# A change to a kernel

A Trainium2 kernel in Tile for eight cores. Each change is traced through the code before it is run; then its result is given, and at the end why.

## The inputs

From the reference program:

~~~python
D_MODEL = 1024
BATCH = 1
SEQ = 1024
DEPTH = 1
D_MIX = D_MODEL
CONV_WIDTH = D_MIX // 2
CONV_K = 3
ATTN_HEADS = 8
HEAD_DIM = 64
ATTN_WIDTH = ATTN_HEADS * HEAD_DIM
IDX_HEADS = 8
IDX_DIM = 64
TOPK_MAX = 256
Q_BLOCK = 128
GROUP_DIM = 64
N_GROUPS = D_MIX // GROUP_DIM
NORM_EPS = 1e-6
NEG_INF = -1e30
IN_SPLIT_SIZES = (CONV_WIDTH, CONV_WIDTH, CONV_WIDTH, CONV_WIDTH,
                  ATTN_WIDTH, ATTN_WIDTH, ATTN_WIDTH, ATTN_WIDTH,
                  IDX_HEADS * IDX_DIM, IDX_DIM, IDX_HEADS)
IN_COLS = sum(IN_SPLIT_SIZES)
kernel_name = "hybrid_shortconv_dsa_alibi_adaln"
_drawn_inputs = setup_float32
def setup_float32(seed: int = 0) -> dict:
    key = jax.random.key(0)
    ks = jax.random.split(key, 12)
    f32 = jnp.float32
    x = jax.random.normal(ks[0], (BATCH, SEQ, D_MODEL), f32)
    c = jax.random.normal(ks[1], (BATCH, D_MODEL), f32)
    w_ada = jax.random.normal(ks[2], (DEPTH, D_MODEL, 3 * D_MODEL), f32) * (0.5 * D_MODEL ** -0.5)
    b_ada = jax.random.normal(ks[3], (DEPTH, 3 * D_MODEL), f32) * 0.02
    w_in = jax.random.normal(ks[4], (DEPTH, D_MODEL, IN_COLS), f32) * (D_MODEL ** -0.5)
    conv_w = jax.random.normal(ks[5], (DEPTH, CONV_K, CONV_WIDTH), f32) * (CONV_K ** -0.5)
    conv_b = jax.random.normal(ks[6], (DEPTH, CONV_WIDTH), f32) * 0.02
    idx_k_gain = 1.0 + 0.02 * jax.random.normal(ks[7], (DEPTH, IDX_DIM), f32)
    idx_k_bias = 0.02 * jax.random.normal(ks[8], (DEPTH, IDX_DIM), f32)
    mix_norm_gain = 1.0 + 0.02 * jax.random.normal(ks[9], (DEPTH, D_MIX), f32)
    w_out = jax.random.normal(ks[10], (DEPTH, D_MIX, D_MODEL), f32) * (D_MIX ** -0.5)
    final_gain = 1.0 + 0.02 * jax.random.normal(ks[11], (D_MODEL,), f32)
    return {"x": x, "c": c, "w_ada": w_ada, "b_ada": b_ada, "w_in": w_in,
            "conv_w": conv_w, "conv_b": conv_b, "idx_k_gain": idx_k_gain,
            "idx_k_bias": idx_k_bias, "mix_norm_gain": mix_norm_gain,
            "w_out": w_out, "final_gain": final_gain}
def setup_float32(seed=0):
    import zlib
    import numpy as np
    out = dict(_drawn_inputs(seed))
    spreads = {}
    factors = {'conv_b': 8.0,
     'idx_k_gain': 4.777,
     'idx_k_bias': 5.523,
     'mix_norm_gain': 8.0,
     'final_gain': 2.824}
    for name, (base, spread) in spreads.items():
        noise = np.random.default_rng([zlib.crc32(name.encode()), seed]).standard_normal(out[name].shape)
        drawn = base * np.exp(spread * noise) if base else spread * noise
        out[name] = __import__('jax').numpy.asarray(drawn.astype(out[name].dtype))
    for name, factor in factors.items():
        out[name] = (out[name] * factor).astype(out[name].dtype)
    return out
def setup_inputs():
    return {k: jnp.asarray(v).astype(jnp.bfloat16) for k, v in setup_float32(0).items()}
~~~

## The kernel

This version passes the check below.

~~~python
from contextlib import ExitStack
import numpy as np
from statistics import NormalDist
import ml_dtypes
from concourse import bass, mybir
from concourse.kernels.custom_comms.mesh import tile_mesh_allgather_device
A = mybir.AluOpType
F = mybir.ActivationFunctionType
BF = mybir.dt.bfloat16
F32 = mybir.dt.float32
X = mybir.AxisListType.X
SH = ("core_a", "core_b", "hbm")
NB = ml_dtypes.bfloat16
WIN = 16
K = 256
TG = K - WIN / 2 - 0.5
SECANT_AT = (1, 4)
STEPS = [0.9, 0.7, 0.7, 0.7, 0.7, 0.7]
NIT = len(STEPS) + 1
def input_shard_spec():
    return {
        "w_ada": (None, None, SH),
        "b_ada": (None, SH),
        "conv_w": (None, None, SH),
        "conv_b": (None, SH),
    }
def _consts():
    i = np.arange(128)
    j, t = i // 16, i % 16
    mats = [np.eye(128, dtype=np.float32)]
    for d in (1, 2):
        same = np.zeros((128, 128), np.float32)
        prev = np.zeros((128, 128), np.float32)
        wrap = np.zeros((128, 128), np.float32)
        for p in range(128):
            if t[p] >= d:
                same[p - d, p] = 1
            else:
                tt = t[p] - d + 16
                prev[16 * j[p] + tt, p] = 1
                if j[p] > 0:
                    wrap[16 * (j[p] - 1) + tt, p] = 1
        mats += [same, prev, wrap]
    mats = np.stack(mats, 1).astype(NB)
    slopes = np.array([2.0 ** -(h + 1) for h in range(8)])
    s = np.arange(1024)
    kaug = np.zeros((4, 8, 1024), np.float32)
    kaug[0] = slopes[:, None] * (s // 8 * 8)
    kaug[1] = slopes[:, None] * (s % 8)
    kaug[2:] = 1.0
    caus = np.zeros((8, 128, 1024), np.float32)
    qaug = np.zeros((8, 4, 8, 128), np.float32)
    NS = 8 + WIN + 1
    scal = np.zeros((8, 128, NS), np.float32)
    for r in range(8):
        q = 128 * j + 16 * r + t
        caus[r] = np.where(s[None] <= q[:, None], 0.0, -1e30)
        caus[r, 0:64, 512:] = 0.0
        qaug[r, 0:2] = 1.0
        qaug[r, 2] = -slopes[:, None] * (q // 8 * 8)
        qaug[r, 3] = -slopes[:, None] * (q % 8)
        for p in range(128):
            n = q[p] + 1.0
            z = NormalDist().inv_cdf(1 - TG / n) if n > TG + 1 else -2.2
            z = min(max(z, -2.2), 2.5)
            act = q[p] >= K
            scal[r, p, 0] = z if act else 0.0
            scal[r, p, 1] = 1.0 / (n * NormalDist().pdf(z))
            scal[r, p, 2] = 0.0 if act else -1e20
            scal[r, p, 3] = min(n, K)
            scal[r, p, 8:] = -999.0
            if act:
                scal[r, p, 9:] = K - np.arange(1, WIN + 1) - TG
            else:
                scal[r, p, 8] = n - TG
    return mats, kaug.astype(NB), caus.astype(NB), qaug.astype(NB), scal
def kernel(tc, ins, outs):
    nc = tc.nc
    G = [list(range(8))]
    V, P, C, PE, SY = nc.vector, nc.gpsimd, nc.scalar, nc.tensor, nc.sync
    mats_n, kaug_n, caus_n, qaug_n, scal_n = _consts()
    NS = scal_n.shape[-1]
    mats_d = nc.inline_tensor(mats_n, name="cmats")
    kaug_d = nc.inline_tensor(kaug_n, name="ckaug")
    caus_d = nc.inline_tensor(caus_n, name="ccaus")
    qaug_d = nc.inline_tensor(qaug_n, name="cqaug")
    scal_d = nc.inline_tensor(scal_n, name="cscal")
    x, c, w_ada, b_ada, w_in = ins["x"], ins["c"], ins["w_ada"], ins["b_ada"], ins["w_in"]
    pid = nc.partition_id()
    def after(ins_, dep, sync=True):
        cls = mybir.DependencyClass.Sync if sync else mybir.DependencyClass.NoSync
        tc.add_manual_dep(ins_.ins, dep.ins.name, mybir.DependencyInfo(cls, mybir.DependencyReason.DATA), reason="order")
    with tc.sbuf_pool(name="sb", bufs=1) as sb, tc.sbuf_pool(name="wk", bufs=4) as wk, \
            tc.psum_pool(name="ps", bufs=6) as psp, tc.psum_pool(name="pp", bufs=2) as ppp, \
            ExitStack() as stack, \
            tc.manual_schedule(engines={mybir.EngineType.DVE, mybir.EngineType.Pool, mybir.EngineType.PE, mybir.EngineType.Activation}):
        T = lambda shape, dt, name, tag=None: sb.tile(shape, dt, name=name, tag=tag or name)
        PS = lambda name, shape=[128, 512], dt=F32: psp.tile(shape, dt, name=name, tag="s")
        PO = lambda name, shape=[128, 512], dt=F32: ppp.tile(shape, dt, name=name, tag="o")
        stg = T([11, 128], BF, "stg")
        SY.dma_start(out=stg[0:8], in_=c[0].rearrange("(k p) -> k p", p=128))
        mats = T([128, 7, 128], BF, "mats")
        SY.dma_start(out=mats[:, 0], in_=mats_d[:, 0])
        SY.dma_start(out=stg[8:11], in_=b_ada[0].rearrange("(k p) -> k p", p=128))
        wada = T([128, 8, 384], BF, "wada")
        wav = w_ada[0].rearrange("(k p) n -> p k n", p=128)
        SY.dma_start(out=wada[:, 0:5], in_=wav[:, 0:5])
        SY.dma_start(out=wada[:, 5:8], in_=wav[:, 5:8])
        xo = T([128, 1024], BF, "xo")
        xv = x[0].rearrange("(j r t) d -> j r t d", j=8, r=8)
        SY.dma_start(out=xo[:], in_=xv[:, bass.ds(pid, 1)])
        widx = T([128, 8, 584], BF, "widx")
        wiv = w_in[0].rearrange("(k p) n -> p k n", p=128)[:, :, 4096:4680]
        SY.dma_start(out=widx[:, :, 512:584], in_=wiv[:, :, 512:584])
        SY.dma_start(out=widx[:, 0:4, 0:512], in_=wiv[:, 0:4, 0:512])
        wtail = SY.dma_start(out=widx[:, 4:8, 0:512], in_=wiv[:, 4:8, 0:512])
        stg2 = T([2, 128], BF, "stg2")
        for n, nm in enumerate(("idx_k_gain", "idx_k_bias")):
            SY.dma_start(out=stg2[n:n + 1].rearrange("o (a b) -> o a b", a=2), in_=ins[nm][0:1, :].unsqueeze(1).broadcast_to([1, 2, 64]))
        scal = T([128, NS], F32, "scal")
        SY.dma_start(out=scal[:], in_=scal_d[bass.ds(pid, 1)].rearrange("o p f -> (o p) f"))
        wcol = T([128, 8, 8, 64], BF, "wcol")
        order = [4, 5, 6, 7, 0, 1, 2, 3]
        wv = w_in[0].rearrange("(k p) n -> p k n", p=128)[:, :, 0:4096].rearrange("p k (g r c) -> p k g r c", g=8, r=8)
        def load_w(n):
            return SY.dma_start(out=wcol[:, :, n], in_=wv[:, :, order[n], bass.ds(pid, 1)].rearrange("p k o c -> p k (o c)"))
        load_w(0), load_w(1)
        caus = T([128, 1024], BF, "caus")
        SY.dma_start(out=caus[:], in_=caus_d[bass.ds(pid, 1)].rearrange("o p f -> (o p) f"))
        ident = mats[:, 0]
        wrm = T([128, 512], BF, "wrm")
        P.memset(wrm[:], 0.0)
        ones = T([128, 128], BF, "ones")
        P.memset(ones[:], 1.0)
        nhalf = T([128, 8], F32, "nhalf")
        P.memset(nhalf[:], -0.5)
        phalf = T([128, 1], F32, "phalf")
        P.memset(phalf[:], 0.5)
        S = T([128, 1024], F32, "S")
        P.memset(S[0:64, 512:1024], -1e30)
        vst = T([128, 8, 65], BF, "vst")
        P.memset(vst[:, :, 64:65], 1.0)
        tm = T([128, WIN + 1], F32, "tm")
        P.memset(tm[:, 0:1], -1e29)
        Pt = T([128, 8, 8, 128], BF, "Pt")
        md = T([128, 8, 3], F32, "md")
        kia = T([128, 8, 2, 128], BF, "kia")
        halls = [T([128, 8, 4, 128], BF, f"hall{q}") for q in range(2)]
        kall = T([68, 8, 1024], BF, "kall")
        qall = T([68, 8, 128], BF, "qall")
        vall = T([128, 8, 8, 65], BF, "vall")
        yrc = T([128, 8, 64], BF, "yrc")
        yra = T([64, 8, 128], BF, "yra")
        cc = stack.enter_context(tc.collective(replica_groups=G, sems=9, shared_outs=[
            md[:], kia[:], halls[0][:], halls[1][:], kall[:], qall[:], vall[:], yra[:], yrc[:]]))
        nsem = iter(cc.sems)
        def gather(dst, src):
            sem = next(nsem)
            inc = cc.remote_dma_broadcast_einops(dst, src, remote_sem=sem, repeat="R p f -> S p R f")
            return lambda: cc.wait_inc(sem, inc, acquire=[dst])
        def alltoall(dst, src):
            sem = next(nsem)
            inc = cc.remote_dma_broadcast_einops(dst, src, remote_sem=sem, rearrange="R p S f -> S p R f")
            return lambda: cc.wait_inc(sem, inc, acquire=[dst])
        def warm(n, rhs, lhs=None):
            d = PS("wrmp")
            for i in range(n):
                PE.matmul(d[:], ones[:] if lhs is None else lhs, rhs, start=True, stop=True)
        for j in range(1, 8):
            P.memset(Pt[:, j, :, 0:16 * j], 0.0)
        warm(4, wrm[:])
        pt = PS("pt", [128, 11], BF)
        PE.transpose(pt[:], stg[:], ident[0:11, 0:11])
        th8 = T([128, 8], F32, "th8")
        C.activation(out=th8[:], in_=pt[:, 0:8], func=F.Tanh, scale=0.5)
        ca32 = T([128, 8], F32, "ca32")
        V.scalar_tensor_tensor(out=ca32[:], in0=th8[:], scalar=1.0, in1=pt[:, 0:8], op0=A.add, op1=A.mult)
        ca = T([128, 8, 2], BF, "ca")
        V.tensor_copy(out=ca[:, :, 0], in_=ca32[:])
        V.tensor_tensor(out=ca[:, :, 1], in0=ca32[:], in1=ca[:, :, 0], op=A.subtract)
        bT = T([128, 3], F32, "bT")
        V.tensor_copy(out=bT[:], in_=pt[:, 8:11])
        idf = T([128, 128], F32, "idf")
        P.tensor_copy(out=idf[:], in_=ident)
        sq = T([128, 1024], BF, "sq")
        st1 = T([128, 8], F32, "st1")
        C.activation(out=sq[:, 0:512], in_=xo[:, 0:512], func=F.Square, accum_out=st1[:, 0:1])
        V.scalar_tensor_tensor(out=sq[:, 512:1024], in0=xo[:, 512:1024], scalar=1.0, in1=xo[:, 512:1024], op0=A.mult, op1=A.mult, accum_out=st1[:, 6:7])
        warm(4, wrm[:], ident)
        pm = PS("pm", [128, 3, 2])
        for g in range(3):
            for k in range(8):
                PE.matmul(pm[:, g], wada[:, k, 128 * g:128 * g + 128], ca[:, k], start=(k == 0), stop=(k == 7))
        mod = T([128, 3], F32, "mod")
        V.scalar_tensor_tensor(out=bT[:], in0=pm[:, :, 0], scalar=0.5, in1=bT[:], op0=A.mult, op1=A.add)
        modi = V.scalar_tensor_tensor(out=mod[:], in0=pm[:, :, 1], scalar=0.5, in1=bT[:], op0=A.mult, op1=A.add)
        after(wtail, modi)
        gather(md[:], mod[:])()
        mdv = md[:].rearrange("p a b -> p (a b)")
        warm(3, xo[:, 0:512])
        def rstd_of(dst, src, inv_n, w, E=V):
            E.tensor_scalar(out=dst, in0=src, scalar1=inv_n, scalar2=1e-6, op0=A.mult, op1=A.add)
            P.tensor_tensor(out=dst, in0=dst, in1=nhalf[:, 0:w], op=A.pow)
        V.tensor_tensor(out=st1[:, 0:1], in0=st1[:, 0:1], in1=st1[:, 6:7], op=A.add)
        rstd_of(st1[:, 1:2], st1[:, 0:1], 1.0 / 1024, 1)
        rd = T([128, 2, 128], BF, "rd")
        V.tensor_scalar(out=rd[:, 0], in0=ident, scalar1=st1[:, 1:2], scalar2=None, op0=A.mult)
        V.scalar_tensor_tensor(out=rd[:, 1], in0=ident, scalar=st1[:, 1:2], in1=rd[:, 0], op0=A.mult, op1=A.subtract)
        sc1 = T([128, 8], F32, "sc1")
        hhi = T([128, 8, 128], BF, "hhi")
        hlo = T([128, 8, 128], BF, "hlo")
        h32 = T([128, 8, 128], F32, "h32")
        pxs = []
        for kk in range(2):
            for nm in ("pxA", "pxV"):
                px = PS(nm, [128, 4, 128])
                pxs.append(px)
                for k in range(4):
                    for u in range(2):
                        PE.matmul(px[:, k], xo[:, 512 * kk + 128 * k:512 * kk + 128 * k + 128], rd[:, u], start=(u == 0), stop=(u == 1))
        pt2 = PS("pt2", [128, 2], BF)
        PE.transpose(pt2[:], stg2[:], ident[0:2, 0:2])
        stT = T([128, 2], F32, "stT")
        C.copy(out=stT[:], in_=pt2[:])
        V.tensor_scalar(out=sc1[:], in0=mdv[:, 8:16], scalar1=1.0, scalar2=None, op0=A.add)
        for k in range(8):
            pxA, pxV = pxs[2 * (k // 4)], pxs[2 * (k // 4) + 1]
            C.activation(out=hhi[:, k], in_=pxA[:, k % 4], func=F.Identity, scale=sc1[:, k:k + 1], bias=mdv[:, k:k + 1])
            V.tensor_scalar(out=h32[:, k], in0=pxV[:, k % 4], scalar1=sc1[:, k:k + 1], scalar2=mdv[:, k:k + 1], op0=A.mult, op1=A.add)
            if k % 2:
                (V if k == 7 else P).tensor_tensor(out=hlo[:, k - 1:k + 1], in0=h32[:, k - 1:k + 1], in1=hhi[:, k - 1:k + 1], op=A.subtract)
            if k == 3:
                hw0 = gather(halls[0][:].rearrange("p r k i -> p r (k i)"), hhi[:, 0:4].rearrange("p k i -> p (k i)"))
        pkw = PS("pkw", [128, 72])
        pqi = PS("pqi")
        for k in range(8):
            PE.matmul(pkw[:], hhi[:, k], widx[:, k, 512:584], start=(k == 0), stop=False)
            PE.matmul(pqi[:], hhi[:, k], widx[:, k, 0:512], start=(k == 0), stop=False)
        for k in range(8):
            PE.matmul(pkw[:], hlo[:, k], widx[:, k, 512:584], start=False, stop=(k == 7))
        for k in range(8):
            PE.matmul(pqi[:], hlo[:, k], widx[:, k, 0:512], start=False, stop=(k == 7))
        bn = T([128, 6], F32, "bn")
        mvv = T([128, 4], F32, "mvv")
        V.bn_stats(out=bn[:], in_=pkw[:, 0:64])
        V.bn_aggr(out=mvv[:, 0:2], in_=bn[:])
        rstd_of(mvv[:, 2:3], mvv[:, 1:2], 1.0, 1)
        wsg = T([128, 8], F32, "wsg")
        wab = T([128, 8], F32, "wab")
        V.tensor_scalar(out=wsg[:], in0=pkw[:, 64:72], scalar1=0.0, scalar2=2.0, op0=A.is_ge, op1=A.mult)
        V.tensor_scalar(out=wsg[:], in0=wsg[:], scalar1=-1.0, scalar2=None, op0=A.add)
        V.tensor_tensor(out=wab[:], in0=pkw[:, 64:72], in1=wsg[:], op=A.mult)
        kn = T([128, 2, 64], F32, "kn")
        V.tensor_scalar(out=kn[:], in0=pkw[:, 0:64].unsqueeze(1).broadcast_to([128, 2, 64]), scalar1=mvv[:, 0:1], scalar2=mvv[:, 2:3], op0=A.subtract, op1=A.mult)
        pkA = PS("pkA")
        pkV = PS("pkV")
        for pk in (pkA, pkV):
            PE.transpose(pk[:, 0:128], kn[:].rearrange("p a b -> p (a b)"), idf[:])
        kim = T([128, 2, 128], BF, "kim")
        k32 = T([128, 128], F32, "k32")
        C.activation(out=kim[:, 0], in_=pkA[:, 0:128], func=F.Identity, scale=stT[:, 0:1], bias=stT[:, 1:2])
        V.tensor_scalar(out=k32[:], in0=pkV[:, 0:128], scalar1=stT[:, 0:1], scalar2=stT[:, 1:2], op0=A.mult, op1=A.add)
        kimi = V.tensor_tensor(out=kim[:, 1], in0=k32[:], in1=kim[:, 0], op=A.subtract)
        kw_ = gather(kia[:].rearrange("p r u i -> p r (u i)"), kim[:].rearrange("p u i -> p (u i)"))
        hw1 = gather(halls[1][:].rearrange("p r k i -> p r (k i)"), hhi[:, 4:8].rearrange("p k i -> p (k i)"))
        kw_()
        hw0()
        hw1()
        hown = lambda k: halls[k // 4][:, :, k % 4]
        lw = load_w(2)
        after(lw, kimi)
        for n in (3, 5, 6, 4, 7):
            load_w(n)
        SY.dma_start(out=mats[:, 1:7], in_=mats_d[:, 1:7])
        cw = T([128, 4, 64], BF, "cw")
        SY.dma_start(out=cw[:, 0:3].rearrange("p a b -> p (a b)"), in_=ins["conv_w"][:].rearrange("o k c -> o (k c)").broadcast_to([128, 192]))
        gca = T([128, 64], BF, "gca")
        gcv = T([128, 1], BF, "gcv")
        mg = ins["mix_norm_gain"]
        SY.dma_start(out=gca[:], in_=mg[0:1, bass.ds(pid * 64, 64)].broadcast_to([128, 64]))
        SY.dma_start(out=gcv[64:128], in_=mg[0, bass.ds(pid * 64 + 512, 64)].unsqueeze(1))
        SY.dma_start(out=cw[:, 3], in_=ins["conv_b"][0:1, :].broadcast_to([128, 64]))
        SY.dma_start(out=kall[64:68], in_=kaug_d[:])
        SY.dma_start(out=qall[64:68], in_=qaug_d[bass.ds(pid, 1)].rearrange("o a h i -> (o a) h i"))
        wsp = T([128, 4], F32, "wsp")
        wap = T([128, 4], F32, "wap")
        qi = T([128, 8, 2, 64], BF, "qi")
        pq3 = pqi[:].rearrange("p (h d) -> p h d", h=8)
        C.copy(out=qi[:, :, 0], in_=pq3)
        v42 = lambda ap: ap.rearrange("p (a b) -> p a b", b=2)
        V.tensor_tensor(out=qi[:, :, 1], in0=pq3, in1=qi[:, :, 0], op=A.subtract)
        for dst, src in ((wsp, wsg), (wap, wab)):
            P.tensor_copy(out=dst[64:128], in_=v42(src[64:128])[:, :, 0])
            P.tensor_copy(out=dst[0:64], in_=v42(src[64:128])[:, :, 1])
        gh = T([128, 8], BF, "gh")
        gl = T([128, 8], BF, "gl")
        P.tensor_copy(out=gh[:], in_=mdv[:, 16:24])
        P.tensor_tensor(out=gl[:], in0=mdv[:, 16:24], in1=gh[:], op=A.subtract)
        gd = T([128, 2, 8, 128], BF, "gd")
        for n, g_ in enumerate((gh, gl)):
            P.tensor_tensor(out=gd[:, n], in0=ident.unsqueeze(1).broadcast_to([128, 8, 128]), in1=g_[:].unsqueeze(2).broadcast_to([128, 8, 128]), op=A.mult)
        pqT = PS("pqT", [128, 8, 128], BF)
        for h in range(8):
            PE.transpose(pqT[:, h], qi[:, h].rearrange("p a b -> p (a b)"), ident)
        qiT = T([128, 8, 128], BF, "qiT")
        qiP = T([128, 4, 2, 64], BF, "qiP")
        V.tensor_copy(out=qiT[:], in_=pqT[:])
        pqT4 = pqT[:].rearrange("p (a b) i -> p a b i", b=2)
        C.copy(out=qiP[:, :, 0], in_=pqT4[:, :, 1, 64:128])
        C.copy(out=qiP[:, :, 1], in_=pqT4[:, :, 0, 64:128])
        warm(4, qi[:, 0:4].rearrange("p a b c -> p (a b c)"))
        Pk = T([128, 512], F32, "Pk")
        acc = T([128, 8], F32, "acc")
        V.memset(acc[:], 0.0)
        kiv = kia[:].rearrange("p r u (j t) -> p u j r t", t=16)
        slo, spk = [caus[:, 0:512]], [caus[:, 512:1024]]
        kT = T([64, 1024], BF, "kT")
        qT = T([64, 8, 128], BF, "qT")
        kTv = kT[:].rearrange("p (j r t) -> p r j t", j=8, r=8)
        pqk = [PO("pqk", [128, 4, 128]) for _ in range(2)]
        qkq = [(half, k) for kk in range(2) for half in range(2) for k in range(4 * kk, 4 * kk + 4)]
        def qk_some(n):
            for half, k in qkq[:n]:
                PE.matmul(pqk[half][:], wcol[:, k, 0:2].rearrange("p a b -> p (a b)"), hown(k)[:, 4 * half:4 * half + 4], start=(k == 0), stop=(k == 7))
            del qkq[:n]
        def lower(h):
            ps = PS("ps")
            for u in range(2):
                PE.matmul(ps[:], qiT[:, h], kiv[:, u, 0:4], start=(u == 0), stop=(u == 1))
            R = wk.tile([128, 512], F32, name="R")
            C.activation(out=R[:], in_=ps[:], func=F.Relu, scale=wab[:, h:h + 1], accum_out=acc[:, h:h + 1])
            V.scalar_tensor_tensor(out=S[:, 0:512], in0=R[:], scalar=wsg[:, h:h + 1], in1=slo[-1], op0=A.mult, op1=A.add)
            slo.append(S[:, 0:512])
        def packed(p):
            ps = PS("ps")
            for u in range(2):
                PE.matmul(ps[:], qiP[:, p].rearrange("p a b -> p (a b)"), kiv[:, u, 4:8], start=(u == 0), stop=(u == 1))
            R = wk.tile([128, 512], F32, name="R")
            C.activation(out=R[:], in_=ps[:], func=F.Relu, scale=wap[:, p:p + 1])
            V.scalar_tensor_tensor(out=Pk[:], in0=R[:], scalar=wsp[:, p:p + 1], in1=spk[-1], op0=A.mult, op1=A.add)
            spk.append(Pk[:])
        sst = T([128, 8], F32, "sst")
        j8 = T([128, 8], F32, "j8")
        XU = T([128, 512], F32, "XU")
        NH = 5
        t0, zsd, inv, sd2 = sst[:, 0:1], sst[:, 1:2], sst[:, 2:3], sst[:, 3:4]
        for p in range(4):
            lower(p)
            qk_some(2)
            packed(p)
            qk_some(2)
        C.copy(out=XU[64:128], in_=Pk[0:64])
        lower(4)
        V.tensor_tensor(out=S[64:128, 512:1024], in0=Pk[64:128], in1=XU[64:128], op=A.add)
        C.copy(out=kTv[:, 0:4], in_=pqk[0][64:128].rearrange("p r (j t) -> p r j t", t=16))
        lower(5)
        V.scalar_tensor_tensor(out=j8[:, 0:NH], in0=acc[:, 0:NH], scalar=1.0, in1=acc[:, 0:NH], op0=A.mult, op1=A.mult, accum_out=sd2)
        V.tensor_scalar(out=sd2, in0=sd2, scalar1=2.14 * 8 / NH / 512 ** 2, scalar2=1e-30, op0=A.mult, op1=A.max)
        P.tensor_tensor(out=sd2, in0=sd2, in1=phalf[:], op=A.pow)
        lower(6)
        C.copy(out=kTv[:, 4:8], in_=pqk[1][64:128].rearrange("p r (j t) -> p r j t", t=16))
        gather(kall[0:64], kT[:])()
        lower(7)
        Sb = T([128, 1024], BF, "Sb")
        V.tensor_tensor(out=zsd, in0=sd2, in1=scal[:, 0:1], op=A.mult)
        V.scalar_tensor_tensor(out=inv, in0=sd2, scalar=STEPS[0], in1=scal[:, 1:2], op0=A.mult, op1=A.mult)
        V.scalar_tensor_tensor(out=j8[:], in0=acc[:], scalar=1.0 / 512, in1=wsg[:], op0=A.mult, op1=A.mult, accum_out=t0)
        V.scalar_tensor_tensor(out=t0, in0=t0, scalar=-1.0, in1=zsd, op0=A.mult, op1=A.subtract)
        C.activation(out=Sb[:, 512:1024], in_=S[:, 512:1024], func=F.Identity, bias=t0)
        V.tensor_scalar(out=Sb[:, 0:512], in0=S[:, 0:512], scalar1=t0, scalar2=None, op0=A.add)
        tk = T([128, 16], F32, "tk")
        c_ = lambda i: tk[:, i:i + 1]
        t = scal[:, 2:3]
        e, ep, cl, a_, b_, m_ = c_(0), c_(1), c_(2), c_(3), c_(4), c_(5)
        jb = T([128, 1024], BF, "jb")
        for it in range(NIT):
            ec = (e, ep)[it % 2]
            eo = (ep, e)[it % 2]
            V.tensor_scalar(out=jb[:], in0=Sb[:], scalar1=t, scalar2=-TG, op0=A.is_ge, op1=A.add, accum_out=ec)
            if it == NIT - 1:
                break
            m = STEPS[it]
            if it in SECANT_AT:
                pmul = STEPS[it - 1]
                V.tensor_tensor(out=a_, in0=eo, in1=ec, op=A.subtract)
                V.tensor_scalar(out=b_, in0=a_, scalar1=a_, scalar2=36.0, op0=A.mult, op1=A.max)
                V.reciprocal(out=b_, in_=b_)
                V.scalar_tensor_tensor(out=m_, in0=eo, scalar=a_, in1=b_, op0=A.mult, op1=A.mult)
                V.tensor_scalar(out=m_, in0=m_, scalar1=0.3 / pmul, scalar2=4.0 / pmul, op0=A.max, op1=A.min)
                V.scalar_tensor_tensor(out=inv, in0=m_, scalar=m, in1=inv, op0=A.mult, op1=A.mult)
            V.scalar_tensor_tensor(out=c_(7), in0=ec, scalar=inv, in1=t, op0=A.mult, op1=A.add)
            t = c_(7)
        tmp = T([128, 1024], F32, "tmp")
        V.scalar_tensor_tensor(out=tmp[:], in0=jb[:], scalar=-2e30, in1=S[:], op0=A.mult, op1=A.add)
        for w in range(0, WIN, 8):
            V.max(out=tm[:, 1 + w:9 + w], in_=tmp[:])
            if w + 8 < WIN:
                V.match_replace(out=tmp[:], in_to_replace=tm[:, 1 + w:9 + w], in_values=tmp[:], imm_value=-2e30)
        dth = c_(8)
        jt = T([128, WIN + 1], F32, "jt")
        V.scalar_tensor_tensor(out=jt[:], in0=scal[:, 8:NS], scalar=ec, in1=tm[:], op0=A.is_equal, op1=A.mult, accum_out=dth)
        mb = T([128, 1024], BF, "mb")
        for half in range(2):
            V.tensor_scalar(out=mb[:, 512 * half:512 * half + 512], in0=S[:, 512 * half:512 * half + 512], scalar1=dth, scalar2=None, op0=A.is_ge)
        gz = T([128, 1], F32, "gz")
        P.tensor_scalar(out=gca[:], in0=gca[:], scalar1=0.5, scalar2=None, op0=A.mult)
        P.tensor_scalar(out=gz[64:128], in0=gcv[64:128], scalar1=0.5, scalar2=None, op0=A.mult)
        for half in range(2):
            C.mul(out=qT[:, 4 * half:4 * half + 4], in_=pqk[half][0:64], mul=0.125)
        alltoall(qall[0:64], qT[:])()
        vT = T([64, 1024], BF, "vT")
        zT = T([128, 8, 128], BF, "zT")
        tT = T([128, 8, 128], BF, "tT")
        nat = lambda ap, half: ap[64:128].rearrange("p r (j t) -> p j r t", t=16)[:, 4 * half:4 * half + 4]
        for half in range(2):
            pvz = PO("pvz")
            for k in range(8):
                hn = halls[k // 4][:].rearrange("p r k (j t) -> p k j r t", t=16)[:, k % 4, 4 * half:4 * half + 4]
                PE.matmul(pvz[:], wcol[:, k, 2:4].rearrange("p a b -> p (a b)"), hn, start=(k == 0), stop=(k == 7))
            C.copy(out=vT[:, 512 * half:512 * half + 512], in_=pvz[0:64])
            zin = pvz[64:128].rearrange("p (j r t) -> p j r t", r=8, t=16)
            C.mul(out=nat(zT[:], half), in_=zin, mul=gz[64:128, 0:1])
            C.activation(out=nat(tT[:], half), in_=zin, func=F.Tanh, scale=0.5)
        prj = T([128, 8, 4, 64], BF, "prj")
        def project(r):
            pp = PS("pp", [128, 256])
            for k in range(8):
                PE.matmul(pp[:], hown(k)[:, r], wcol[:, k, 4:8].rearrange("p a b -> p (a b)"), start=(k == 0), stop=(k == 7))
            C.copy(out=prj[:, r].rearrange("p a b -> p (a b)"), in_=pp[:])
        project(0)
        pv = PS("pv", [128, 8, 64], BF)
        for j in range(8):
            PE.transpose(pv[:, j], vT[:, 128 * j:128 * j + 128], ident[0:64, 0:64])
        vc_ = C.copy(out=vst[:, :, 0:64], in_=pv[:])
        gather(vall[:].rearrange("p h j d -> p h (j d)"), vst[:].rearrange("p j d -> p (j d)"))()
        wout = T([128, 8, 1024], BF, "wout")
        wo = SY.dma_start(out=wout[:], in_=ins["w_out"][0].rearrange("(k p) n -> p k n", p=128))
        after(wo, vc_)
        fg = T([128, 1024], BF, "fg")
        SY.dma_start(out=fg[:], in_=ins["final_gain"][:].unsqueeze(0).broadcast_to([128, 1024]))
        saz = T([64, 8, 128], BF, "saz")
        zz = T([128, 8, 128], BF, "zz")
        P.tensor_tensor(out=zz[64:128], in0=tT[64:128], in1=zT[64:128], op=A.mult)
        P.tensor_tensor(out=saz[:], in0=zz[64:128], in1=zT[64:128], op=A.add)
        alltoall(yra[:], saz[:])()
        u = T([128, 8, 64], BF, "u")
        uw = T([128, 3, 8, 64], BF, "uw")
        th = T([128, 8, 64], BF, "th")
        szc = T([128, 8, 64], BF, "szc")
        zg = T([128, 8, 64], BF, "zg")
        bch = lambda ap: ap.unsqueeze(1).broadcast_to([128, 4, 64])
        def conv_in(q):
            rr = slice(4 * q, 4 * q + 4)
            P.tensor_tensor(out=u[:, rr], in0=prj[:, rr, 1], in1=prj[:, rr, 2], op=A.mult)
            for n in range(3):
                P.tensor_tensor(out=uw[:, n, rr], in0=u[:, rr], in1=bch(cw[:, n]), op=A.mult)
            C.activation(out=th[:, rr], in_=prj[:, rr, 3], func=F.Tanh, scale=0.5)
        def logits(j):
            w = 128 - 16 * j
            for b in range(2):
                lg = PS("lg")
                for h in range(4):
                    PE.matmul(lg[:, h * w:h * w + w], kall[:, 4 * b + h, 128 * j:128 * j + 128], qall[:, 4 * b + h, 16 * j:128], start=True, stop=True)
                C.activation(out=Pt[:, j, 4 * b:4 * b + 4, 16 * j:128], in_=lg[:, 0:4 * w].rearrange("p (h w) -> p h w", h=4), func=F.Exp)
        project(1)
        project(2)
        logits(0)
        project(3)
        logits(1)
        conv_in(0)
        project(4)
        logits(2)
        project(5)
        logits(3)
        project(6)
        logits(4)
        project(7)
        conv_in(1)
        for j in range(5, 8):
            logits(j)
        for q in range(2):
            rr = slice(4 * q, 4 * q + 4)
            P.tensor_tensor(out=zg[:, rr], in0=prj[:, rr, 3], in1=bch(gca[:]), op=A.mult)
            P.tensor_tensor(out=szc[:, rr], in0=th[:, rr], in1=zg[:, rr], op=A.mult)
            P.tensor_tensor(out=szc[:, rr], in0=szc[:, rr], in1=zg[:, rr], op=A.add)
        lnj = T([128, 1], F32, "lnj")
        C.activation(out=lnj[:], in_=phalf[:], func=F.Ln)
        mT = T([128, 8, 128], BF, "mT")
        for half in range(2):
            pmT = PS("pmT", [128, 4, 128], BF)
            for j in range(4):
                PE.transpose(pmT[:, j], mb[:, 512 * half + 128 * j:512 * half + 128 * j + 128], ident)
            if half == 0:
                C.copy(out=mT[:, 0:4], in_=pmT[:])
            else:
                V.tensor_copy(out=mT[:, 4:8], in_=pmT[:])
        po = [PO("po", [128, 4, 65]) for _ in range(2)]
        for b in range(2):
            PE.matmul(po[b][:].rearrange("p a b -> p (a b)"), ones[:], wrm[:, 0:260], start=True, stop=False)
        pc = PS("pc", [128, 8, 64])
        def conv_pe():
            PE.matmul(pc[:], ident, uw[:, 2], start=True, stop=False)
            PE.matmul(pc[:], ident, cw[:, 3].unsqueeze(1).broadcast_to([128, 8, 64]), start=False, stop=False)
            for dlt in (1, 2):
                b0 = 1 + 3 * (dlt - 1)
                PE.matmul(pc[:], mats[:, b0], uw[:, 2 - dlt], start=False, stop=False)
                PE.matmul(pc[:, 1:8], mats[:, b0 + 1], uw[:, 2 - dlt, 0:7], start=False, stop=False)
                PE.matmul(pc[:, 0:1], mats[:, b0 + 2], uw[:, 2 - dlt, 7:8], start=False, stop=(dlt == 2))
        for j in range(8):
            V.tensor_tensor(out=Pt[:, j, :, 16 * j:128], in0=Pt[:, j, :, 16 * j:128], in1=mT[:, j, 16 * j:128].unsqueeze(1).broadcast_to([128, 8, 128 - 16 * j]), op=A.mult)
            for h in range(8):
                PE.matmul(po[h // 4][:, h % 4], Pt[:, j, h], vall[:, h, j], start=False, stop=(j == 7 and h % 4 == 3))
            if j == 4:
                conv_pe()
        yc = T([128, 8, 64], F32, "yc")
        V.tensor_tensor(out=yc[:], in0=pc[:], in1=prj[:, :, 0], op=A.mult)
        yq = T([128, 8, 64], F32, "yq")
        gs = T([128, 8], F32, "gs")
        C.activation(out=yq[:], in_=yc[:], func=F.Square)
        o2 = T([128, 8, 64], F32, "o2")
        sm = T([128, 8], F32, "sm")
        go = T([128, 8], F32, "go")
        y2 = T([128, 8, 64], BF, "y2")
        epsb = T([128, 1], F32, "epsb")
        P.memset(epsb[:], 1e-6)
        V.tensor_reduce(out=gs[:], in_=yq[:], axis=X, op=A.add)
        C.activation(out=gs[:], in_=gs[:], func=F.Ln, scale=1.0 / 64, bias=epsb[:])
        C.activation(out=gs[:], in_=gs[:], func=F.Exp, scale=-0.5)
        for b in range(2):
            V.tensor_copy(out=sm[:, 4 * b:4 * b + 4], in_=po[b][:, :, 64])
            C.activation(out=o2[:, 4 * b:4 * b + 4], in_=po[b][:, :, 0:64], func=F.Square)
        V.scalar_tensor_tensor(out=sm[:], in0=sm[:], scalar=64e-6, in1=sm[:], op0=A.mult, op1=A.mult)
        V.tensor_reduce(out=go[:], in_=o2[:], axis=X, op=A.add)
        V.tensor_tensor(out=go[:], in0=go[:], in1=sm[:], op=A.add)
        C.activation(out=go[:], in_=go[:], func=F.Ln, scale=1.0 / 64)
        C.activation(out=go[:], in_=go[:], func=F.Exp, scale=-0.5)
        V.tensor_tensor(out=yc[:], in0=yc[:], in1=gs[:].unsqueeze(2).broadcast_to([128, 8, 64]), op=A.mult)
        V.tensor_tensor(out=szc[:], in0=yc[:], in1=szc[:], op=A.mult)
        alltoall(yrc[:], szc[:])()
        yT = T([128, 8, 128], BF, "yT")
        pw = [PS("pw") for _ in range(2)]
        def proj(k, first, last):
            for half in range(2):
                PE.matmul(pw[half][:], yT[:, k], wout[:, k, 512 * half:512 * half + 512], start=first, stop=last)
        for b in range(2):
            V.tensor_tensor(out=y2[:, 4 * b:4 * b + 4], in0=po[b][:, :, 0:64], in1=go[:, 4 * b:4 * b + 4].unsqueeze(2).broadcast_to([128, 4, 64]), op=A.mult)
            pya = PS("pya", [128, 2, 128], BF)
            for k in range(2):
                PE.transpose(pya[:, k], y2[:, 4 * b + 2 * k:4 * b + 2 * k + 2].rearrange("p a b -> p (a b)"), ident)
            yv = yra[:, 4 * b:4 * b + 4].rearrange("p (k u) i -> p u k i", u=2)
            for uu in range(2):
                V.tensor_tensor(out=yT[64 * uu:64 * uu + 64, 4 + 2 * b:6 + 2 * b], in0=pya[64 * uu:64 * uu + 64], in1=yv[:, uu], op=A.mult)
            for k in range(2):
                proj(4 + 2 * b + k, b == 0 and k == 0, False)
        pyc = PS("pyc", [128, 4, 128], BF)
        for k in range(4):
            PE.transpose(pyc[:, k], yrc[:, 2 * k:2 * k + 2].rearrange("p a b -> p (a b)"), ident)
        C.copy(out=yT[:, 0:2], in_=pyc[:, 0:2])
        C.copy(out=yT[:, 2:4], in_=pyc[:, 2:4])
        gate = T([128, 1024], F32, "gate")
        for half in range(2):
            pg = PS("pg")
            for n in range(2):
                PE.matmul(pg[:], ones[:], gd[:, n, 4 * half:4 * half + 4], start=(n == 0), stop=(n == 1))
            C.copy(out=gate[:, 512 * half:512 * half + 512], in_=pg[:])
        for k in range(4):
            proj(k, False, k == 3)
        xn = T([128, 1024], F32, "xn", "tmp")
        for half in range(2):
            hs = slice(512 * half, 512 * half + 512)
            V.tensor_tensor(out=xn[:, hs], in0=pw[half][:], in1=gate[:, hs], op=A.mult)
            V.tensor_tensor(out=xn[:, hs], in0=xn[:, hs], in1=xo[:, hs], op=A.add)
            C.activation(out=sq[:, hs], in_=xn[:, hs], func=F.Square, accum_out=st1[:, 2 + half:3 + half])
        V.tensor_tensor(out=st1[:, 4:5], in0=st1[:, 2:3], in1=st1[:, 3:4], op=A.add)
        rstd_of(st1[:, 5:6], st1[:, 4:5], 1.0 / 1024, 1)
        om = T([128, 1024], BF, "om")
        V.scalar_tensor_tensor(out=om[:], in0=xn[:], scalar=st1[:, 5:6], in1=fg[:], op0=A.mult, op1=A.mult)
        stack.close()
        oall = T([128, 8, 1024], BF, "oall", "Pt")
        tile_mesh_allgather_device(tc, oall[:], om[:], "R p f -> S p R f", replica_groups=G)
        ov = outs[0][0].rearrange("(j r t) d -> j t r d", j=8, r=8)
        for j in range(8):
            (SY if j % 2 else C).dma_start(out=ov[j], in_=oall[16 * j:16 * j + 16])
~~~

## The check

Each version is built for the chip and then run in the instruction-level simulator with its race detector on. The run must end, and the outputs must be finite and agree with the reference within bounds. A version can fail by a data race, a semaphore race, a deadlock, NaN or inf, wrong values, a read of memory that it has not written, or a refusal by the build. The simulator fills memory that was never written with NaN and refuses most reads of bytes that still belong to an earlier tile. Tile gives a tile its slot at its first write; tiles of one tag take their slots in the order in which the code first writes them, while other ready work may be reordered; a deadlock over slots is found when the kernel is built.

## Change 1, to the kernel above

~~~diff
--- before.py
+++ after.py
@@ -3,7 +3,7 @@
 from statistics import NormalDist
 import ml_dtypes
 from concourse import bass, mybir
-from concourse.kernels.custom_comms.mesh import tile_mesh_allgather_device
+from concourse.replica_groups import get_cc_xor_peer_info
 A = mybir.AluOpType
 F = mybir.ActivationFunctionType
 BF = mybir.dt.bfloat16
@@ -93,7 +93,7 @@
     with tc.sbuf_pool(name="sb", bufs=1) as sb, tc.sbuf_pool(name="wk", bufs=4) as wk, \
             tc.psum_pool(name="ps", bufs=6) as psp, tc.psum_pool(name="pp", bufs=2) as ppp, \
             ExitStack() as stack, \
-            tc.manual_schedule(engines={mybir.EngineType.DVE, mybir.EngineType.Pool, mybir.EngineType.PE, mybir.EngineType.Activation}):
+            tc.manual_schedule(engines={mybir.EngineType.DVE, mybir.EngineType.Pool, mybir.EngineType.SP, mybir.EngineType.PE, mybir.EngineType.Activation}):
         T = lambda shape, dt, name, tag=None: sb.tile(shape, dt, name=name, tag=tag or name)
         PS = lambda name, shape=[128, 512], dt=F32: psp.tile(shape, dt, name=name, tag="s")
         PO = lambda name, shape=[128, 512], dt=F32: ppp.tile(shape, dt, name=name, tag="o")
@@ -197,7 +197,7 @@
         after(wtail, modi)
         gather(md[:], mod[:])()
         mdv = md[:].rearrange("p a b -> p (a b)")
-        warm(3, xo[:, 0:512])
+        warm(9, xo[:, 0:512])
         def rstd_of(dst, src, inv_n, w, E=V):
             E.tensor_scalar(out=dst, in0=src, scalar1=inv_n, scalar2=1e-6, op0=A.mult, op1=A.add)
             P.tensor_tensor(out=dst, in0=dst, in1=nhalf[:, 0:w], op=A.pow)
@@ -218,10 +218,6 @@
                 for k in range(4):
                     for u in range(2):
                         PE.matmul(px[:, k], xo[:, 512 * kk + 128 * k:512 * kk + 128 * k + 128], rd[:, u], start=(u == 0), stop=(u == 1))
-        pt2 = PS("pt2", [128, 2], BF)
-        PE.transpose(pt2[:], stg2[:], ident[0:2, 0:2])
-        stT = T([128, 2], F32, "stT")
-        C.copy(out=stT[:], in_=pt2[:])
         V.tensor_scalar(out=sc1[:], in0=mdv[:, 8:16], scalar1=1.0, scalar2=None, op0=A.add)
         for k in range(8):
             pxA, pxV = pxs[2 * (k // 4)], pxs[2 * (k // 4) + 1]
@@ -240,6 +236,10 @@
             PE.matmul(pkw[:], hlo[:, k], widx[:, k, 512:584], start=False, stop=(k == 7))
         for k in range(8):
             PE.matmul(pqi[:], hlo[:, k], widx[:, k, 0:512], start=False, stop=(k == 7))
+        pt2 = PS("pt2", [128, 2], BF)
+        PE.transpose(pt2[:], stg2[:], ident[0:2, 0:2])
+        stT = T([128, 2], F32, "stT")
+        C.copy(out=stT[:], in_=pt2[:])
         bn = T([128, 6], F32, "bn")
         mvv = T([128, 4], F32, "mvv")
         V.bn_stats(out=bn[:], in_=pkw[:, 0:64])
@@ -308,7 +308,6 @@
         pqT4 = pqT[:].rearrange("p (a b) i -> p a b i", b=2)
         C.copy(out=qiP[:, :, 0], in_=pqT4[:, :, 1, 64:128])
         C.copy(out=qiP[:, :, 1], in_=pqT4[:, :, 0, 64:128])
-        warm(4, qi[:, 0:4].rearrange("p a b c -> p (a b c)"))
         Pk = T([128, 512], F32, "Pk")
         acc = T([128, 8], F32, "acc")
         V.memset(acc[:], 0.0)
@@ -323,12 +322,14 @@
             for half, k in qkq[:n]:
                 PE.matmul(pqk[half][:], wcol[:, k, 0:2].rearrange("p a b -> p (a b)"), hown(k)[:, 4 * half:4 * half + 4], start=(k == 0), stop=(k == 7))
             del qkq[:n]
-        def lower(h):
+        def lower(h, before=None):
             ps = PS("ps")
             for u in range(2):
                 PE.matmul(ps[:], qiT[:, h], kiv[:, u, 0:4], start=(u == 0), stop=(u == 1))
             R = wk.tile([128, 512], F32, name="R")
             C.activation(out=R[:], in_=ps[:], func=F.Relu, scale=wab[:, h:h + 1], accum_out=acc[:, h:h + 1])
+            if before:
+                before()
             V.scalar_tensor_tensor(out=S[:, 0:512], in0=R[:], scalar=wsg[:, h:h + 1], in1=slo[-1], op0=A.mult, op1=A.add)
             slo.append(S[:, 0:512])
         def packed(p):
@@ -339,6 +340,7 @@
             C.activation(out=R[:], in_=ps[:], func=F.Relu, scale=wap[:, p:p + 1])
             V.scalar_tensor_tensor(out=Pk[:], in0=R[:], scalar=wsp[:, p:p + 1], in1=spk[-1], op0=A.mult, op1=A.add)
             spk.append(Pk[:])
+        qk_some(8)
         sst = T([128, 8], F32, "sst")
         j8 = T([128, 8], F32, "j8")
         XU = T([128, 512], F32, "XU")
@@ -346,9 +348,9 @@
         t0, zsd, inv, sd2 = sst[:, 0:1], sst[:, 1:2], sst[:, 2:3], sst[:, 3:4]
         for p in range(4):
             lower(p)
-            qk_some(2)
+            qk_some(1)
             packed(p)
-            qk_some(2)
+            qk_some(1)
         C.copy(out=XU[64:128], in_=Pk[0:64])
         lower(4)
         V.tensor_tensor(out=S[64:128, 512:1024], in0=Pk[64:128], in1=XU[64:128], op=A.add)
@@ -360,12 +362,13 @@
         lower(6)
         C.copy(out=kTv[:, 4:8], in_=pqk[1][64:128].rearrange("p r (j t) -> p r j t", t=16))
         gather(kall[0:64], kT[:])()
-        lower(7)
-        Sb = T([128, 1024], BF, "Sb")
         V.tensor_tensor(out=zsd, in0=sd2, in1=scal[:, 0:1], op=A.mult)
         V.scalar_tensor_tensor(out=inv, in0=sd2, scalar=STEPS[0], in1=scal[:, 1:2], op0=A.mult, op1=A.mult)
-        V.scalar_tensor_tensor(out=j8[:], in0=acc[:], scalar=1.0 / 512, in1=wsg[:], op0=A.mult, op1=A.mult, accum_out=t0)
-        V.scalar_tensor_tensor(out=t0, in0=t0, scalar=-1.0, in1=zsd, op0=A.mult, op1=A.subtract)
+        def guess():
+            V.scalar_tensor_tensor(out=j8[:], in0=acc[:], scalar=1.0 / 512, in1=wsg[:], op0=A.mult, op1=A.mult, accum_out=t0)
+            V.scalar_tensor_tensor(out=t0, in0=t0, scalar=-1.0, in1=zsd, op0=A.mult, op1=A.subtract)
+        lower(7, guess)
+        Sb = T([128, 1024], BF, "Sb")
         C.activation(out=Sb[:, 512:1024], in_=S[:, 512:1024], func=F.Identity, bias=t0)
         V.tensor_scalar(out=Sb[:, 0:512], in0=S[:, 0:512], scalar1=t0, scalar2=None, op0=A.add)
         tk = T([128, 16], F32, "tk")
@@ -413,7 +416,7 @@
         tT = T([128, 8, 128], BF, "tT")
         nat = lambda ap, half: ap[64:128].rearrange("p r (j t) -> p j r t", t=16)[:, 4 * half:4 * half + 4]
         for half in range(2):
-            pvz = PO("pvz")
+            pvz = PS("pvz")
             for k in range(8):
                 hn = halls[k // 4][:].rearrange("p r k (j t) -> p k j r t", t=16)[:, k % 4, 4 * half:4 * half + 4]
                 PE.matmul(pvz[:], wcol[:, k, 2:4].rearrange("p a b -> p (a b)"), hn, start=(k == 0), stop=(k == 7))
@@ -483,8 +486,14 @@
             P.tensor_tensor(out=zg[:, rr], in0=prj[:, rr, 3], in1=bch(gca[:]), op=A.mult)
             P.tensor_tensor(out=szc[:, rr], in0=th[:, rr], in1=zg[:, rr], op=A.mult)
             P.tensor_tensor(out=szc[:, rr], in0=szc[:, rr], in1=zg[:, rr], op=A.add)
+        gate = T([128, 1024], F32, "gate")
+        for half in range(2):
+            pg = PS("pg")
+            for n in range(2):
+                PE.matmul(pg[:], ones[:], gd[:, n, 4 * half:4 * half + 4], start=(n == 0), stop=(n == 1))
+            C.copy(out=gate[:, 512 * half:512 * half + 512], in_=pg[:])
         lnj = T([128, 1], F32, "lnj")
-        C.activation(out=lnj[:], in_=phalf[:], func=F.Ln)
+        C.activation(out=lnj[:], in_=phalf[:], func=F.Sqrt)
         mT = T([128, 8, 128], BF, "mT")
         for half in range(2):
             pmT = PS("pmT", [128, 4, 128], BF)
@@ -524,32 +533,37 @@
         epsb = T([128, 1], F32, "epsb")
         P.memset(epsb[:], 1e-6)
         V.tensor_reduce(out=gs[:], in_=yq[:], axis=X, op=A.add)
-        C.activation(out=gs[:], in_=gs[:], func=F.Ln, scale=1.0 / 64, bias=epsb[:])
-        C.activation(out=gs[:], in_=gs[:], func=F.Exp, scale=-0.5)
+        C.activation(out=gs[:], in_=gs[:], func=F.Sqrt, scale=1.0 / 64, bias=epsb[:])
         for b in range(2):
             V.tensor_copy(out=sm[:, 4 * b:4 * b + 4], in_=po[b][:, :, 64])
             C.activation(out=o2[:, 4 * b:4 * b + 4], in_=po[b][:, :, 0:64], func=F.Square)
         V.scalar_tensor_tensor(out=sm[:], in0=sm[:], scalar=64e-6, in1=sm[:], op0=A.mult, op1=A.mult)
         V.tensor_reduce(out=go[:], in_=o2[:], axis=X, op=A.add)
         V.tensor_tensor(out=go[:], in0=go[:], in1=sm[:], op=A.add)
-        C.activation(out=go[:], in_=go[:], func=F.Ln, scale=1.0 / 64)
-        C.activation(out=go[:], in_=go[:], func=F.Exp, scale=-0.5)
+        C.activation(out=go[:], in_=go[:], func=F.Sqrt, scale=1.0 / 64)
+        V.reciprocal(out=gs[:], in_=gs[:])
         V.tensor_tensor(out=yc[:], in0=yc[:], in1=gs[:].unsqueeze(2).broadcast_to([128, 8, 64]), op=A.mult)
         V.tensor_tensor(out=szc[:], in0=yc[:], in1=szc[:], op=A.mult)
+        V.reciprocal(out=go[:], in_=go[:])
         alltoall(yrc[:], szc[:])()
+        stack.close()
+        oall = [T([128, 8, 512], BF, f"oall{q}", f"hall{q}") for q in range(2)]
+        c2 = stack.enter_context(tc.collective(replica_groups=G, sems=2, shared_outs=[o[:] for o in oall]))
+        warm(10, wrm[:])
         yT = T([128, 8, 128], BF, "yT")
         pw = [PS("pw") for _ in range(2)]
         def proj(k, first, last):
             for half in range(2):
                 PE.matmul(pw[half][:], yT[:, k], wout[:, k, 512 * half:512 * half + 512], start=first, stop=last)
+        pya = [PS("pya", [128, 2, 128], BF) for _ in range(2)]
         for b in range(2):
             V.tensor_tensor(out=y2[:, 4 * b:4 * b + 4], in0=po[b][:, :, 0:64], in1=go[:, 4 * b:4 * b + 4].unsqueeze(2).broadcast_to([128, 4, 64]), op=A.mult)
-            pya = PS("pya", [128, 2, 128], BF)
             for k in range(2):
-                PE.transpose(pya[:, k], y2[:, 4 * b + 2 * k:4 * b + 2 * k + 2].rearrange("p a b -> p (a b)"), ident)
+                PE.transpose(pya[b][:, k], y2[:, 4 * b + 2 * k:4 * b + 2 * k + 2].rearrange("p a b -> p (a b)"), ident)
+        for b in range(2):
             yv = yra[:, 4 * b:4 * b + 4].rearrange("p (k u) i -> p u k i", u=2)
             for uu in range(2):
-                V.tensor_tensor(out=yT[64 * uu:64 * uu + 64, 4 + 2 * b:6 + 2 * b], in0=pya[64 * uu:64 * uu + 64], in1=yv[:, uu], op=A.mult)
+                V.tensor_tensor(out=yT[64 * uu:64 * uu + 64, 4 + 2 * b:6 + 2 * b], in0=pya[b][64 * uu:64 * uu + 64], in1=yv[:, uu], op=A.mult)
             for k in range(2):
                 proj(4 + 2 * b + k, b == 0 and k == 0, False)
         pyc = PS("pyc", [128, 4, 128], BF)
@@ -557,12 +571,6 @@
             PE.transpose(pyc[:, k], yrc[:, 2 * k:2 * k + 2].rearrange("p a b -> p (a b)"), ident)
         C.copy(out=yT[:, 0:2], in_=pyc[:, 0:2])
         C.copy(out=yT[:, 2:4], in_=pyc[:, 2:4])
-        gate = T([128, 1024], F32, "gate")
-        for half in range(2):
-            pg = PS("pg")
-            for n in range(2):
-                PE.matmul(pg[:], ones[:], gd[:, n, 4 * half:4 * half + 4], start=(n == 0), stop=(n == 1))
-            C.copy(out=gate[:, 512 * half:512 * half + 512], in_=pg[:])
         for k in range(4):
             proj(k, False, k == 3)
         xn = T([128, 1024], F32, "xn", "tmp")
@@ -572,12 +580,29 @@
             V.tensor_tensor(out=xn[:, hs], in0=xn[:, hs], in1=xo[:, hs], op=A.add)
             C.activation(out=sq[:, hs], in_=xn[:, hs], func=F.Square, accum_out=st1[:, 2 + half:3 + half])
         V.tensor_tensor(out=st1[:, 4:5], in0=st1[:, 2:3], in1=st1[:, 3:4], op=A.add)
-        rstd_of(st1[:, 5:6], st1[:, 4:5], 1.0 / 1024, 1)
-        om = T([128, 1024], BF, "om")
-        V.scalar_tensor_tensor(out=om[:], in0=xn[:], scalar=st1[:, 5:6], in1=fg[:], op0=A.mult, op1=A.mult)
+        C.activation(out=st1[:, 5:6], in_=st1[:, 4:5], func=F.Sqrt, scale=1.0 / 1024, bias=epsb[:])
+        V.reciprocal(out=st1[:, 5:6], in_=st1[:, 5:6])
+        om = [T([128, 512], BF, f"om{q}") for q in range(2)]
+        for q in range(2):
+            hs = slice(512 * q, 512 * q + 512)
+            V.scalar_tensor_tensor(out=om[q][:], in0=xn[:, hs], scalar=st1[:, 5:6], in1=fg[:, hs], op0=A.mult, op1=A.mult)
+        for arm in tc.SwitchCoreId([mybir.EngineType.Pool]):
+            rank = arm.logical % 8
+            base = arm.logical - rank
+            if rank:
+                peer = get_cc_xor_peer_info(arm.logical, rank, node_id_4=arm.node_id_4)
+                for q in range(2):
+                    c2.remote_dma(oall[q][:, rank], om[q][:], remote_sem=c2.sems[q], pid=peer.peer_pid,
+                                  routing_id=peer.peer_routing_id, dma_engine_mask=peer.peer_dma_mask)
+            else:
+                total = sum(bin(get_cc_xor_peer_info(base + r, r, node_id_4=arm.node_id_4).peer_dma_mask).count("1") for r in range(1, 8))
+                c2.wait_entry_barrier(synchronizes=[o[:] for o in oall])
+                for q in range(2):
+                    c2.wait_inc(c2.sems[q], total, acquire=[oall[q][:]])
         stack.close()
-        oall = T([128, 8, 1024], BF, "oall", "Pt")
-        tile_mesh_allgather_device(tc, oall[:], om[:], "R p f -> S p R f", replica_groups=G)
         ov = outs[0][0].rearrange("(j r t) d -> j t r d", j=8, r=8)
-        for j in range(8):
-            (SY if j % 2 else C).dma_start(out=ov[j], in_=oall[16 * j:16 * j + 16])
+        for q in range(2):
+            SY.dma_start(out=ov[:, :, 0, 512 * q:512 * q + 512], in_=om[q][:])
+        for q in range(2):
+            for j in range(8):
+                SY.dma_start(out=ov[j][:, 1:8, 512 * q:512 * q + 512], in_=oall[q][16 * j:16 * j + 16, 1:8])
~~~

### Trace

1. The hunks, in the diff's order.
- Import: `get_cc_xor_peer_info` replaces the allgather helper.
- `manual_schedule` gains SP, so SP DMAs keep written order.
- `warm(9, xo...)`: more matmuls into one "s" bank.
- `pt2`/`stT` move behind the `pqi` matmuls ("s" tag).
- `warm(4, qi...)` is removed.
- `lower` gains `before`. `qk_some(8)` goes first, then 1+1 per trip.
- `guess()` writes `t0` inside `lower(7)`.
- `pvz` moves from tag "o" to "s".
- `gate` moves earlier. Ln/Exp become Sqrt and reciprocal on `gs` and `go`, and so does `rstd_of` on `st1`.
- `stack.close()` moves up. `oall` becomes two tiles on tags `hall0`/`hall1`, and a second collective has 2 semaphores.
- `pya` becomes two banks.
- `om` is split in two, a per-core switch sends it, and all output DMAs go on SP.

2. SP order: can it wait on itself? `after(wtail, modi)` parks `wtail` until `modi`. `modi` needs `pm` (`wada`, `ca`) and `bT` (`stg`, `ident`). Those DMAs are all written before `wtail`. The Vector and Scalar work ahead of `modi` also needs `xo`, likewise earlier. The later SP loads (`stg2`, `scal`, `wcol`, `caus`) have readers only after `modi`. `lw` waits for `kimi`, which needs `widx`, `stg2` and `mod`, all ahead of it. `wo` waits for `vc_`, which needs `wcol` group 3, loaded earlier. No cycle appears.

3. `pt2` order on "s" (six slots): wrmp, pt, wrmp, pm, wrmp, four px, pkw, pqi, pt2, pkA, pkV. `pt2` is the twelfth tile and takes a slot whose earlier holder is a px or older tile. Those px readers produce `hhi`/`h32`, which the `pkw` and `pqi` matmuls already need. `C.copy(out=stT...)` still precedes `kim` and `k32`, the first readers. Closed by that order.

4. `qkq` has 2·2·4 = 16 entries. The first call takes half 0 k 0..3 and half 1 k 0..3. The four trips take two each: half 0 k 4,5; half 0 k 6,7; half 1 k 4,5; half 1 k 6,7. Each bank sees start at k=0 and stop at k=7. `wcol[:, k, 0:2]` comes from `load_w(0), load_w(1)`, and `hown` was acquired by `hw0()`/`hw1()`. The first `kTv` copy follows the loop, so both banks are complete.

5. Does `guess` read `acc` column 7 too early? In `lower(7, guess)` the Relu with `accum_out=acc[:, 7:8]` is written before `before()`. `zsd` and `inv` now precede it, and `sd2` was finished after `lower(5)`. `t0` is ready before `Sb`. Nothing is lost.

6. `pvz` on "s": its three Scalar readers follow within each half. Tag "o" then holds only the `pqk` pair and the `po` pair. The last reads of `pqk` are the `C.mul` into `qT`, before `po` is first written. No slot wait closes into a ring.

7. Sqrt: `gs` becomes sqrt(sum/64 + 1e-6) and then its reciprocal, the same quantity as exp(-0.5·ln). For `go`, the added 64e-6·sm² divided by 64 keeps the same epsilon. `epsb` is memset before its first read. In Scalar order gs, o2, go and Vector order reduce gs, reduce go, reciprocal gs, neither engine waits on a later entry of the other. The Trainium skill's ScalarE page says loads are placed before activations that need another set, so the change of set costs time only.

8. The tail's "s" tiles by first write are wrmp, pya0, pya1, pw0, pw1, pyc: six. `wrmp` has no reader, and `pc` is read by `yc` before. `gate` uses `gd` and `ones`, both written long before. `pw[half]` starts with b=0, k=0 and stops at k=3 of the second loop. These match the old sums.

9. `oall[q]` is 8·512·2 = 8192 bytes per partition, equal to `halls[q]` at 8·4·128·2 = 8192. The last hall reads are the `pvz` and `project(7)` matmuls, before `c2` opens. Space and local lifetime fit. `yra` and `yrc` are acquired before the first `stack.close()` and are only read locally after.

10. The exchange, per core. Rank 1: `peer` is 1 xor 1 = 0, and it sends into `oall[q][:, 1]` there. Rank 4: peer 4 xor 4 = 0, slot 4. Rank 7: peer 0, slot 7. Rank 0 takes the `else` and waits for `total` on `c2.sems[0]` and `c2.sems[1]`, summed over r = 1..7 from the same mask function the senders use. Each slot on core 0 is filled once per half, and slot 0 is covered by `om`. Does a sender wait for core 0's entry? Only rank 0 calls `wait_entry_barrier` explicitly; the inside of `remote_dma` is left out, so this is undecided.

11. What fills `oall` on cores 1 to 7? No `remote_dma` has any of them as destination, and no local instruction writes `oall`. Their arm contains no `wait_inc` either. Yet `SY.dma_start(out=ov[j][:, 1:8, ...], in_=oall[q][16 * j:16 * j + 16, 1:8])` stands outside the switch, so all eight cores execute it. On core 3, j=0, q=0 it reads partitions 0..15, slots 1..7, of bytes last written as `halls[0]`. The replaced allgather filled these on every core.

12. Could those cores' output be immaterial? Core 0's output is complete: row group 0 from `om`, groups 1..7 from `oall`. If only core 0's tensor is compared, the values agree. The read itself still takes bytes that belonged to `hall0`/`hall1`, and the stated check refuses such a read. Whether opening `c2` with `shared_outs` hands the bytes over on a core that receives nothing is not printed.

13. Output shapes: `ov[j][:, 1:8, 512q:512q+512]` is [16, 7, 512], equal to the source. `ov[:, :, 0, ...]` has 8·16·512 elements against 128·512.

14. Weighing: scheduling, slots, arithmetic and core 0's gather hold. The one exposed access is the unconditional read of `oall` on cores 1 to 7, which no printed line writes. It would occur on every schedule. The forecast is a refused stale read there; a pass remains quite possible if only core 0's result counts and the collective takes over the bytes.

Verdict before the run: it reads memory that it has not written, or goes out of bounds (chance of passing: 45 in 100).

### Result

The version read memory that it had not written, or went out of bounds.

~~~text
concourse.bass_interp.WorkerFailure: Worker process crashed during simulation: 2 (exit code 1), 3 (exit code 1), 4 (exit code 1), 5 (exit code 1), 6 (exit code 1)
Worker 2 raised RuntimeError: Attempt to read data for sbuf tensor oall0_960 (id: 114) accessed memory that's potentially conflicting with
- hall0_156 (line 97, id: 25)
(The other workers' errors are in this exception's `raised`, and on stderr.)
~~~

## Trying a fix

Step 11 found it: worker 2 reads `oall0_960` (id 114) on bytes of `hall0_156` (line 97, id 25), and workers 3 to 6 crashed too. The send reaches rank 0 only. Each core's gather must fill all eight slots, its own included, before the stores.

~~~diff
--- before.py
+++ after.py
@@ -587,22 +587,10 @@
             hs = slice(512 * q, 512 * q + 512)
             V.scalar_tensor_tensor(out=om[q][:], in0=xn[:, hs], scalar=st1[:, 5:6], in1=fg[:, hs], op0=A.mult, op1=A.mult)
-        for arm in tc.SwitchCoreId([mybir.EngineType.Pool]):
-            rank = arm.logical % 8
-            base = arm.logical - rank
-            if rank:
-                peer = get_cc_xor_peer_info(arm.logical, rank, node_id_4=arm.node_id_4)
-                for q in range(2):
-                    c2.remote_dma(oall[q][:, rank], om[q][:], remote_sem=c2.sems[q], pid=peer.peer_pid,
-                                  routing_id=peer.peer_routing_id, dma_engine_mask=peer.peer_dma_mask)
-            else:
-                total = sum(bin(get_cc_xor_peer_info(base + r, r, node_id_4=arm.node_id_4).peer_dma_mask).count("1") for r in range(1, 8))
-                c2.wait_entry_barrier(synchronizes=[o[:] for o in oall])
-                for q in range(2):
-                    c2.wait_inc(c2.sems[q], total, acquire=[oall[q][:]])
+        incs = [c2.remote_dma_broadcast_einops(oall[q][:], om[q][:], remote_sem=c2.sems[q], repeat="R p f -> S p R f") for q in range(2)]
+        for q in range(2):
+            c2.wait_inc(c2.sems[q], incs[q], acquire=[oall[q][:]])
         stack.close()
         ov = outs[0][0].rearrange("(j r t) d -> j t r d", j=8, r=8)
         for q in range(2):
-            SY.dma_start(out=ov[:, :, 0, 512 * q:512 * q + 512], in_=om[q][:])
-        for q in range(2):
             for j in range(8):
-                SY.dma_start(out=ov[j][:, 1:8, 512 * q:512 * q + 512], in_=oall[q][16 * j:16 * j + 16, 1:8])
+                SY.dma_start(out=ov[j][:, :, 512 * q:512 * q + 512], in_=oall[q][16 * j:16 * j + 16])
~~~

Each half is pushed by all eight cores into slot R of every `oall[q]`, and `acquire` holds the stores until its count arrives. Slot 0 then comes from rank 0 on every core, so the separate `om` store is dropped. The new risk is the reuse of the `hall` bytes by remote writes in a second collective, and an ordering fault hidden by the first crash. The form of the call equals the gathers that already pass, which weighs towards a pass. Chance of passing: 84 in 100.

The patched version passed the check.

The run confirms that every core may read all eight slots once its own count has arrived. It was not run on a chip. The patch cures the fault but gives up the gather to one core; the split halves and `c2` stay. The "must fill all eight slots" goes too far: own rows could come from `om`, or only rank 0 could store, if only its output is compared. Dropping the `om` store also mends slot 0 on ranks 1 to 7, which got their own rows.

## Why change 1 failed

The rule is the one given under "The check": most reads of bytes that still belong to an earlier tile are refused, this DMA's among them. Tags `hall0` and `hall1` give `oall` the halls' slots, and only a write to the new tile, local or remote, would take the bytes over on a given core. Before the change, the allgather wrote `oall` on every core ahead of the stores, although that tile reused the slot of `Pt`.

By the code, a chip would only copy old hall bytes into the outputs of cores that receive no result, and rank 0 would be unharmed by this read. Not run.

The trace in hindsight. The forecast was right. Steps 11 and 12 decided it, and what they say of the send and of the read holds. The numbers hold when recounted: 16 `qkq` entries as 8 plus 4 times 2; 8192 bytes for both `oall` and hall tiles; peer 0 for ranks 1, 4 and 7. The result settles step 12's doubt: opening `c2` with `shared_outs` does not hand the bytes over on a core that receives nothing. Step 10 left the sender's entry wait open because the inside of `remote_dma` is not printed; the failure does not turn on it. The patched version replaces that call by a broadcast, so its pass does not settle the point, nor whether the outputs of cores 1 to 7 are compared.

To carry over. When an all-core gather becomes a gather to one core, check each unconditional read of the gathered tile on the cores that no longer receive, above all if the tile takes over an earlier tile's slot by its tag.
